# A change to a kernel

A Trainium2 kernel in raw Bass. Each change is traced through the code before it is run; then its result is given, and at the end why.

## The inputs

From the reference program:

~~~python
D_MODEL = 1024
BATCH = 1
SEQ = 512
DEPTH = 2
GRID_W = 64
CTX_LEN = 256
N_MOD = 9
D_FF = 2816
MACARON = 0.5
A_HEADS = 8
QK_NOPE = 64
QK_ROPE = 32
V_DIM = 64
Q_RANK = 384
KV_RANK = 256
A_WIDTH = A_HEADS * V_DIM
ATTN_SCALE = 1.0 / math.sqrt(QK_NOPE + QK_ROPE)
ROPE_BASE = 10000.0
Q_BLOCK = 128
CHUNK = 128
B_GROUPS = 4
B_GROUP_CH = 128
B_WIDTH = B_GROUPS * B_GROUP_CH
OFF_KV = Q_RANK
OFF_KR = Q_RANK + KV_RANK
OFF_B = OFF_KR + QK_ROPE
IN_E = OFF_B + 2 * B_WIDTH
CONV_W = 31
LN_EPS = 1e-5
RMS_EPS = 1e-6
ALPHA = (2 * DEPTH) ** 0.25
BETA = (8 * DEPTH) ** -0.25
N_EVEN = (DEPTH + 1) // 2
N_ODD = DEPTH // 2
_first_inputs = first_inputs
_narrow_inputs = first_inputs
DEPTH_2 = 1
GLA_HEADS = 4
GLA_DK = 128
GLA_DV = 128
GLA_RANK = 16
GLA_TAU = 16.0
GLA_CHUNK = 16
DIL_PATTERNS = ((128, 1), (512, 4), (2048, 16))
DIL_GROUPS = 3
DIL_HEADS = 4
DIL_DH = 128
DIL_BLOCK = 128
N_GROUPS = 4
EXPERTS_PER_GROUP = 8
N_EXPERTS = N_GROUPS * EXPERTS_PER_GROUP
TOP_K = 2
def setup_inputs(seed=0):
    out = dict(first_inputs(seed))
    for name, value in second_inputs(seed + 1).items():
        if name != "x":
            out[name + "_2"] = value
    return out
def setup_inputs(seed=0):
    import zlib
    import numpy as np
    out = dict(_drawn_inputs(seed))
    spreads = {}
    factors = {'gla_out_norm_g_2': 3.579,
     'dil_q_norm_g_2': 8.0,
     'dil_k_norm_g_2': 8.0,
     'b_branch_gate_2': 8.0,
     'b_router_group_2': 6.793,
     'b_router_expert_2': 6.36,
     'norm2_g_2': 2.827}
    for name, (base, spread) in spreads.items():
        noise = np.random.default_rng([zlib.crc32(name.encode()), seed]).standard_normal(out[name].shape)
        drawn = base * np.exp(spread * noise) if base else spread * noise
        out[name] = jnp.asarray(drawn.astype(out[name].dtype))
    for name, factor in factors.items():
        out[name] = (out[name] * factor).astype(out[name].dtype)
    return out
~~~

## The kernel

This version passes the check below. Parts that the changes do not touch are left out, as marked.

~~~python
import math
from contextlib import ExitStack
import concourse.bass as bass
from concourse import mybir
P = 128
ACT = mybir.ActivationFunctionType
ALU = mybir.AluOpType
AXX = mybir.AxisListType.X
F32 = mybir.dt.float32
F32R = mybir.dt.float32r
U32 = mybir.dt.uint32
I32 = mybir.dt.int32
D = 1024
KD = D // P
S = 512
C = 256
T0 = S + C
ST = S // P
# ... lines 19 to 25 left out
HEADS = 8
NOPE, ROPE, VD = 64, 32, 64
# ... lines 28 to 33 left out
GH = 4
# ... lines 35 to 37 left out
GROUPS = 3
# ... lines 39 to 48 left out
COLUMN = {}
# ... lines 50 to 56 left out
    def sem(self, name):
        s = self.nc.alloc_semaphore(name)
        self.stage_sems.append(s)
        return s
# ... lines 61 to 65 left out
    def __init__(self, layer, first, count, conds, early=False):
        self.layer, self.first, self.count, self.conds, self.early = layer, first, count, conds, early
# ... lines 68 to 87 left out
    def __init__(self, ring, landed):
        self.ring, self.landed = ring, landed
        self.sections, self.total, self.issued, self.taken, self.entered = [], 0, 0, 0, 0
        self.used = {}
    def plan(self, bodies, tail, source, per=SLOTS):
# ... lines 93 to 110 left out
        for n, (base, per, bodies, tail, _) in enumerate(self.sections):
# ... lines 112 to 133 left out
        base, per, bodies, tail, _ = self.sections[self.entered - 1]
# ... lines 135 to 176 left out
        kk = 2 * (r - KD)
# ... lines 178 to 251 left out
        sb = lambda n, shape, dt=F32: st.enter_context(nc.sbuf_tensor(n, shape, dt))
# ... lines 253 to 256 left out
        sem = lambda n: k.sem(f"ld_{n}")
# ... lines 258 to 261 left out
        s_hi, s_lo, s_done, s_xt, s_xa, s_xd, s_row, s_gate, s_cols, s_ch, s_pad = (
            sem("w_hi"), sem("w_lo"), sem("products"), sem("x_turned"), sem("x_copied_act"), sem("x_copied_dve"), sem("mod_rows"),
            sem("gate_rows"), sem("mod_columns"), sem("chain"), sem("cond_padded"))
# ... lines 265 to 421 left out
def ffn_stage(k, name, l, s, idx, segments, extra=None, norm=None, gate=None):
# ... lines 423 to 428 left out
    with ExitStack() as st:
        sb = lambda n, shape, dt: st.enter_context(nc.sbuf_tensor(f"{name}_{n}", shape, dt))
# ... lines 431 to 434 left out
        sem = lambda n: k.sem(f"{name}_{n}")
# ... lines 436 to 439 left out
        s_acc, s_col, s_ch, s_sum = sem("modulation_sums"), sem("modulation_columns"), sem("chain"), sem("x_sum")
# ... lines 441 to 447 left out
        G, U, Y = k.PS[0:2], k.PS[2:4], k.PS[0:2]
# ... lines 449 to 615 left out
            def scaled(kk):
                if norm:
                    dve.tensor_tensor(k.X[:, kk, 0:T], k.X[:, kk, 0:T], k.rstd[:, 0:T], ALU.mult).then_inc(s_nrm, 1)
# ... lines 619 to 656 left out
    def __init__(self, k):
        self.sem = {n: [k.sem(f"norm_{n}{u}") for u in range(2)] for n in STEPS}
        self.chain, self.cols, self.rescaled, self.kept = (k.sem(f"norm_{n}") for n in ("chain", "columns", "rescaled", "kept"))
        self.done = {n: 0 for n in STEPS}
        self.norms, self.n_kept, self.n = 0, 0, [0]
class Boundary:
    def __init__(self, k, st, name, ledger, columns, bufs, operand, keeps=True, **changed):
        sb = lambda n: st.enter_context(k.nc.sbuf_tensor(f"{name}_{n}", [P, KD], F32))
        self.k, self.ledger, self.gain, self.shift, self.source = k, ledger, *columns, k.X
        self.h_hi, self.h_lo = operand
        self.R, self.ssq, self.sq, self.z = bufs
        self.A, self.B, self.AG, self.AB = (sb(n) for n in ("scale", "shift", "alpha_gain", "alpha_shift"))
        self.base = dict(ledger.done)
        for n, count in STEPS.items():
            ledger.done[n] += changed.get(n, count)
        ledger.norms += 1
        self.nth = ledger.norms
        self.kept_before = ledger.n_kept
        ledger.n_kept += KD if keeps else 0
    def wait(self, eng, what, n, u):
        eng.wait_ge(self.ledger.sem[what][u], self.base[what] + n)
# ... lines 678 to 686 left out
    def sums(self, u):
        x = self.k.PS[2 * u + 1]
        return x[:, 512:512 + HALF], x[:, 512 + HALF:1024]
# ... lines 690 to 704 left out
    def act_root(self, act, u, nth=0):
        R = self.R[:, self.half(u)]
        self.wait(act, "rs", nth + 1, u)
        self.inc(act.activation(R, R, ACT.Ln), "root", u)
        self.wait(act, "root", 2 * nth + 1, u)
        self.inc(act.activation(R, R, ACT.Exp, scale=-0.5), "root", u)
# ... lines 711 to 720 left out
    def dve_centre(self, dve, u, kk):
        if kk == 0:
            self.wait(dve, "mean", 1, u)
            self.wait_added(dve, KD, u)
        self.inc(dve.scalar_tensor_tensor(self.x(u, kk), self.sums(u)[0], -1.0 / D, self.x(u, kk), ALU.mult, ALU.add), "centred", u)
# ... lines 726 to 732 left out
        self.inc(dve.tensor_scalar(self.R[:, self.half(u)], self.sums(u)[1], 1.0 / D, LN_EPS, ALU.mult, ALU.add), "rs", u)
# ... lines 734 to 761 left out
    def pool_keep(self, pool, kk):
        pool.wait_ge(self.ledger.rescaled, self.kept_before + kk + 1)
        pool.tensor_scalar(self.k.X[:, kk, 0:S], self.k.X[:, kk, 0:S], self.AB[:, kk:kk + 1], 0.0, ALU.add, ALU.add).then_inc(self.ledger.kept, 1)
# ... lines 765 to 772 left out
    def wait_kept(self, eng):
        eng.wait_ge(self.ledger.kept, self.kept_before + KD)
class Modulated(Boundary):
    def __init__(self, k, st, name, ledger, l, idx, ln, bufs, operand, bias=None):
        super().__init__(k, st, name, ledger, [k.col[:, COLUMN[n] + ln:COLUMN[n] + ln + KD] for n in ("ln_g", "ln_b")], bufs, operand)
        self.mod, self.idx, self.bias = k.mod[l], idx, bias
# ... lines 779 to 781 left out
        shift, scale = self.mod[:, 0, j:j + 8], self.mod[:, 0, j + 8:j + 16]
# ... lines 783 to 791 left out
class Activated(Boundary):
    def __init__(self, k, st, name, ledger, columns, bufs, operand):
        super().__init__(k, st, name, ledger, columns, bufs, operand, keeps=False, added=0, tiles=0)
        self.source = self.finished = None
# ... lines 796 to 802 left out
        for kk in range(KD):
# ... lines 804 to 813 left out
        self.inc(dve.tensor_scalar(self.R[:, self.half(u)], self.variance(u), 1.0 / D, LN_EPS, ALU.mult, ALU.add), "rs", u)
# ... lines 815 to 820 left out
        self.inc(dve.tensor_tensor(self.z[:, kk % 4, :], self.x(u, kk), self.R[:, self.half(u)], ALU.mult), "scaled", u)
# ... lines 822 to 830 left out
class Twice(Boundary):
    def __init__(self, k, st, name, ledger, columns, second_gain, bufs, operand):
        super().__init__(k, st, name, ledger, columns, bufs, operand, squared=2 * KD, var=2, rs=2, root=4, scaled=2 * KD)
        self.second_gain = second_gain
    def columns(self, dve):
        dve.sem_inc(self.ledger.cols, 1)
    def dve_normal(self, dve, u, kk):
        if kk == 0:
            self.wait(dve, "root", 2, u)
# ... lines 840 to 846 left out
    def act_square_again(self, act, u, kk):
        if kk == 0:
            self.wait(act, "acc", KD - 1, u)
        self.wait(act, "scaled", kk + 1, u)
        self.inc(act.activation(self.sq[:, kk, :], self.x(u, kk), ACT.Square, bias=self.shift[:, kk:kk + 1]), "squared", u)
    def pe_var_again(self, pe, u):
        for kk in range(KD):
            self.wait(pe, "squared", KD + kk + 1, u)
            ins = pe.matmul(self.sums(u)[0], self.k.ones[:], self.sq[:, kk, :], start=kk == 0, stop=kk == KD - 1)
        self.inc(ins, "var", u)
    def dve_rs_again(self, dve, u):
        self.wait(dve, "var", 2, u)
        self.inc(dve.tensor_scalar(self.R[:, self.half(u)], self.sums(u)[0], 1.0 / D, RMS_EPS, ALU.mult, ALU.add), "rs", u)
    def dve_scale(self, dve, u, kk):
        if kk == 0:
            self.wait(dve, "root", 4, u)
        self.slot_free(dve, u, kk)
        self.inc(dve.scalar_tensor_tensor(self.z[:, kk % 4, :], self.x(u, kk), self.shift[:, kk:kk + 1], self.R[:, self.half(u)],
                                          ALU.add, ALU.mult), "scaled", u)
    def act_hi(self, act, u, kk):
        self.wait(act, "scaled", KD + kk + 1, u)
        self.inc(act.activation(self.h_hi[:, kk, self.half(u)], self.z[:, kk % 4, :], ACT.Copy, scale=self.second_gain(kk)), "hi", u)
    def dve_lo(self, dve, u, kk):
        self.wait(dve, "hi", kk + 1, u)
# ... lines 871 to 880 stand in the diff
class Opening:
# ... lines 882 to 900 left out
class Ffn(Opening):
    def __init__(self, k, st, name, l, s, idx, extra, bufs, base):
# ... lines 903 to 907 left out
        sem = lambda n: k.sem(f"{name}_{n}")
        (self.s_hi, self.s_lo, self.s_mod, self.s_xhi, self.s_xlo, self.s_tile, self.s_silu, self.s_mul, self.s_fhi, self.s_flo, self.s_scaled,
         self.s_add) = (sem("weights_hi"), sem("weights_lo"), sem("modulated"), sem("h_hi"), sem("h_lo"), sem("tiles"), sem("silu"),
                        sem("product"), sem("hidden_hi"), sem("hidden_lo"), sem("scaled"), sem("added"))
        self.s_nrm, self.s_xn, self.s_acc, self.s_col, self.s_ch, self.s_sum = (
            sem("x_scaled"), sem("x_normed"), sem("modulation_sums"), sem("modulation_columns"), sem("chain"), sem("x_sum"))
        self.n = [0]
        self.cols = k.PS[3][:, T0:T0 + 144].rearrange("p (m w) -> p m w", w=2)
        self.loads = 2 + FGS * self.per + len(group_loads(FREST, extra))
# ... lines 917 to 928 left out
    def sync(self, sp):
        def used(first, n):
# ... lines 931 to 938 left out
        before = sum(extras_of(n, self.extra)[:steps[0]])
# ... lines 940 to 955 left out
    def pe_chunk(self, pe, i, n, c, x_ready=None):
        k = self.k
        G, U, Y = k.PS[0:2], k.PS[2:4], k.PS[0:2]
# ... lines 959 to 1089 left out
        before = sum(extras_of(n, self.extra)[:c])
# ... lines 1091 to 1126 left out
        first = self.extra.first
# ... lines 1128 to 1134 left out
    def __init__(self, k, st, name, source, bufs, base):
        self.k, self.source, self.base = k, source, base
        self.x_hi, self.x_lo, self.w_hi, self.w_lo = bufs
        sem = lambda n: k.sem(f"{name}_{n}")
        self.s_xhi, self.s_xlo, self.s_hi, self.s_lo = sem("x_hi"), sem("x_lo"), sem("weights_hi"), sem("weights_lo")
        self.loads = 4
# ... lines 1141 to 1173 left out
        for kk in range(KD):
# ... lines 1175 to 1203 left out
    def __init__(self, k, st, name, bufs, base, Y, out, tmp, diag):
        self.k, self.base, self.Y, self.out, self.tmp, self.diag = k, base, Y, out, tmp, diag
        self.h_hi, self.h_lo, self.w_hi, self.w_lo = bufs
        sem = lambda n: k.sem(f"{name}_{n}")
        self.s_hi, self.s_lo, self.s_tile, self.s_gate, self.s_value, self.s_edges = (
            sem("weights_hi"), sem("weights_lo"), sem("tiles"), sem("gates"), sem("values"), sem("edges"))
        self.s_diag, self.s_tap, self.s_acc, self.s_out = sem("diagonals"), sem("taps"), sem("sums"), sem("convolved")
        self.loads = 8
        self.bias, self.wdw, self.bdw = (norm_columns(k, n) for n in ("o_b_pw1", "o_w_dw", "o_b_dw"))
        self.n_acc = 0
        self.first_diag = [sum(ON_PE[:m]) for m in range(KD + 1)]
        self.n_diag = 0
# ... lines 1216 to 1300 left out
        pair = (2 * q, 2 * q + 1)
# ... lines 1302 to 1345 left out
    def __init__(self, k, st, name, bufs, spare, base):
        self.k, self.base, self.spare = k, base, spare
        self.h_hi, self.h_lo, self.w_hi, self.w_lo = bufs
        sem = lambda n: k.sem(f"{name}_{n}")
        self.s_hi, self.s_lo = ([sem(f"{n}{c}") for c in range(4)] for n in ("weights_hi", "weights_lo"))
        self.loads = 4
        self.order = [[2 * c + b for c in self.ORDER[u] for b in range(2)] for u in range(2)]
# ... lines 1353 to 1392 left out
    def __init__(self, k, st, name, bufs, base, out):
        self.k, self.base, self.out = k, base, out
        self.h_hi, self.h_lo, self.w_hi, self.w_lo = bufs
        sem = lambda n: k.sem(f"{name}_{n}")
        self.s_hi, self.s_lo, self.s_tile, self.s_out = sem("weights_hi"), sem("weights_lo"), sem("tiles"), sem("gates")
        self.loads = 2
# ... lines 1399 to 1412 left out
def centre_and_square(dve, nb, u, during=lambda kk: None):
    for kk in range(KD):
# ... lines 1415 to 1419 left out
def scale_and_split(dve, nb, u, during=lambda kk: None):
    nb.dve_scale(dve, u, 0)
    for kk in range(KD):
# ... lines 1423 to 1426 left out
class Crossing:
    def __init__(self, nb, gate, order, bank, following, first=0, done=None, free=(4, 6), sums=(3, 4, 1), adds=None):
        self.nb, self.gate, self.order, self.bank, self.following, self.first = nb, gate, order, bank, following, first
        self.done, self.free = first if done is None else done, free
        self.mean_at, self.var_tile, self.var_at = sums
        self.adds = adds or dict(mean=[0], centre={4: [1]}, var=[2, 3], sweep={0: [4], 1: [5], 2: [6], 4: [7]})
# ... lines 1433 to 1444 left out
    def pool_sums(self, pool):
        for u in range(2):
            for j in range(1, KD - 1):
                self.nb.pool_sum(pool, u, self.order[u], j)
    def pool_keeps(self, pool):
        for kk in range(KD):
            self.nb.pool_keep(pool, kk)
    def pool(self, pool):
        self.pool_sums(pool)
        self.pool_keeps(pool)
    def act(self, act):
        nb, following = self.nb, self.following
        for kk in range(KD):
# ... lines 1458 to 1461 left out
        for kk in range(KD):
# ... lines 1463 to 1466 left out
        for kk in range(KD):
            nb.act_square(act, 1, kk)
        nb.act_root(act, 1)
        for kk in range(KD):
            nb.act_hi(act, 1, kk)
    def dve_add(self, dve, u, x):
        nb, m = self.nb, self.order[u][x]
# ... lines 1474 to 1493 left out
    def dve(self, dve, prepare=lambda: None):
        self.dve_first_half(dve, prepare)
        scale_and_split(dve, self.nb, 0, lambda kk: self.second(dve, self.adds["sweep"].get(kk, ())))
        self.following.dve_lo(dve, 0, 1, FG)
        self.second(dve, self.adds.get("late", ()))
        centre_and_square(dve, self.nb, 1)
        self.nb.dve_rs(dve, 1)
        scale_and_split(dve, self.nb, 1)
    def dve_keep(self, dve, c):
        if c in (2, 3, 4, 5):
            self.nb.dve_rescale(dve, 2 * (c - 2))
            self.nb.dve_rescale(dve, 2 * (c - 2) + 1)
        if c == FG:
            self.nb.wait_kept(dve)
class CrossingTwice(Crossing):
    def pe_head(self, pe):
        nb = self.nb
# ... lines 1511 to 1518 left out
    def act(self, act):
        nb, following = self.nb, self.following
        for kk in range(KD):
# ... lines 1522 to 1525 left out
        for kk in range(KD):
# ... lines 1527 to 1530 left out
        for kk in range(KD):
            nb.act_hi(act, 0, kk)
            nb.act_square(act, 1, kk)
        nb.act_root(act, 1)
        for kk in range(KD):
            nb.act_square_again(act, 1, kk)
        nb.act_root(act, 1, 1)
        for kk in range(KD):
            nb.act_hi(act, 1, kk)
    def dve(self, dve, prepare=lambda: None):
        nb, following = self.nb, self.following
        self.dve_first_half(dve, prepare)
        for kk in range(KD):
            nb.dve_normal(dve, 0, kk)
# ... lines 1545 to 1554 stand in the diff
        nb.dve_rs(dve, 1)
        for kk in range(KD):
# ... lines 1557 to 1559 left out
class Activation(Crossing):
    def __init__(self, nb, following, after):
        self.nb, self.following, self.after, self.order = nb, following, after, [list(range(KD))] * 2
# ... lines 1563 to 1573 left out
    def pool(self, pool):
        for j in range(1, KD - 1):
            for u in range(2):
                self.nb.pool_sum(pool, u, self.order[u], j)
    def act(self, act):
        nb = self.nb
        for kk in range(KD):
            nb.act_square(act, 0, kk)
        nb.act_root(act, 0)
        for kk in range(KD):
            nb.act_hi(act, 0, kk)
        self.following.act_chunk(act, 2)
        for kk in range(KD):
# ... lines 1587 to 1589 left out
        for kk in range(KD):
            nb.act_hi(act, 1, kk)
    def dve(self, dve):
        nb, after = self.nb, self.after
        nb.dve_last_sum(dve, 0, self.order[0])
        nb.dve_last_sum(dve, 1, self.order[1])
        for kk in range(KD):
            nb.dve_centre(dve, 0, kk)
        nb.dve_rs(dve, 0)
        self.following.chunk_lo(dve, 0)
        scale_and_split(dve, nb, 0)
        self.following.chunk_lo(dve, 2)
        def early(at):
            return lambda kk: [after.dve_add(dve, 0, x) for x in at.get(kk, ())]
        centre_and_square(dve, nb, 1, early({3: (0, 1), 7: (2,)}))
        nb.dve_rs(dve, 1)
        self.following.chunk_lo(dve, 3)
        after.dve_add(dve, 0, 3)
        scale_and_split(dve, nb, 1, early({1: (4,), 5: (5,)}))
ON_PE = (10, 10, 11, 11, 11, 11, 12, 12)
def trunk(k, room, operand, gates):
    nc, W = k.nc, k.weights
    with ExitStack() as st:
        sb = lambda n, shape, dt=F32: st.enter_context(nc.sbuf_tensor(f"trunk_{n}", shape, dt))
# ... lines 1614 to 1618 left out
        ledger = Ledger(k)
# ... lines 1620 to 1629 left out
        n12 = Twice(k, st, "n12", ledger, (of_col("ln_g", 40), of_col("ln_b", 40)), norm_columns(k, "norm1_g_2"), norm_bufs, operand)
        with ExitStack() as hidden:
            f_hi, f_lo = (hidden.enter_context(nc.sbuf_tensor(f"trunk_{n}", [P, FG, S], F32R)) for n in ("hidden_hi", "hidden_lo"))
        with ExitStack() as convolved:
            conv_out = convolved.enter_context(nc.sbuf_tensor("trunk_convolved", [P, KD, S], F32))
            spare = [convolved.enter_context(nc.sbuf_tensor(f"trunk_spare{i}", [P, SLOT], F32R)) for i in range(2)]
# ... lines 1636 to 1656 left out
        to_last = CrossingTwice(n12, gate(1, 2), by_tail, n12.bank, last,
# ... lines 1658 to 1664 left out
        def _(pool):
# ... lines 1666 to 1669 left out
            to_conv.pool_sums(pool)
            for kk in range(KD):
# ... lines 1672 to 1679 stand in the diff
            out.pe_rest(pe, n01, lambda u, x, kk: to_one.pe_in_tail(pe, u, x, kk))
            to_one.pe_head(pe)
# ... lines 1682 to 1732 left out
        def _(dve):
# ... lines 1734 to 1749 left out
            def through(stage, before, over):
# ... lines 1751 to 1753 left out
                stage.dve_group(dve, FGS, FREST, tail=True)
# ... lines 1755 to 1763 left out
            n10.wait_kept(dve)
# ... lines 1765 to 1770 stand in the diff
    if m > 1:
        dve.wait_ge(done, m - 1)
    before = k.X[:, 0, 0:T] if m == 1 else k.x_sum[:, 0:T]
    dve.tensor_tensor(k.x_sum[:, 0:T], before, k.X[:, m, 0:T], ALU.add).then_inc(done, 1)
class Job:
    def __init__(self, pe, act=None, dve=None, chunk=None):
        self.pe, self.act, self.dve, self.chunk = pe, act, dve, chunk
class InputNorm:
    def __init__(self, k, st, segments, z, squares, idx):
        sb = lambda n, shape: st.enter_context(k.nc.sbuf_tensor(f"n00_{n}", shape, F32))
        self.k, self.segments, self.z, self.idx = k, segments, z, idx
        self.sq, self.ssq, self.R = *squares, sb("rstd", [P, T0])
        self.A, self.B = sb("scale", [P, 2, KD]), sb("shift", [P, 2, KD])
        self.AG, self.AB = sb("alpha_gain", [P, KD]), sb("alpha_shift", [P, KD])
        sem = lambda n: k.sem(f"n00_{n}")
        (self.s_mean, self.s_cen, self.s_sq, self.s_var, self.s_rs, self.s_root, self.s_cols, self.s_z, self.s_rescaled, self.s_chain,
         self.s_acc) = (
            sem("mean"), sem("centred"), sem("squared"), sem("var"), sem("rs"), sem("root"), sem("columns"), sem("scaled"), sem("rescaled"),
            sem("chain"), sem("square_sums"))
        self.mu, self.var = k.PS[0][:, 0:T0], k.PS[1][:, 0:T0]
# ... lines 1791 to 1793 left out
    def pe(self, pe):
# ... lines 1795 to 1798 left out
        for kk in range(KD):
            pe.wait_ge(self.s_sq, kk + 1)
# ... lines 1801 to 1807 left out
    def act(self, act):
        for kk in range(KD):
# ... lines 1810 to 1813 left out
            act.activation(self.sq[:, kk % 2, :], self.k.X[:, kk, :], ACT.Square).then_inc(self.s_sq, 1)
# ... lines 1815 to 1823 left out
    def dve_columns(self, dve):
        n = [0]
        link = lambda ins: chained(dve, self.s_chain, n, ins)
        gain, shift = (self.k.col[:, COLUMN[x]:COLUMN[x] + KD] for x in ("ln_g", "ln_b"))
# ... lines 1828 to 1836 left out
    def dve_centre(self, dve):
        dve.wait_ge(self.s_mean, 1)
        for kk in range(KD):
            dve.scalar_tensor_tensor(self.k.X[:, kk, :], self.mu, -1.0 / D, self.k.X[:, kk, :], ALU.mult, ALU.add).then_inc(self.s_cen, 1)
            if 2 <= kk <= self.BY_DVE:
                self.dve_square_sum(dve, kk - 1)
        dve.wait_ge(self.s_var, KD)
        dve.tensor_scalar(self.R[:], self.var, 1.0 / D, LN_EPS, ALU.mult, ALU.add).then_inc(self.s_rs, 1)
# ... lines 1845 to 1865 left out
    def pool_keep(self, pool, s):
        pool.wait_ge(self.s_cols, 1)
        pool.wait_ge(s.x_lo, len(self.steps()))
        for kk in range(KD):
            x = self.k.X[:, kk, 0:S]
            pool.tensor_tensor(x, x, self.R[:, 0:S], ALU.mult).then_inc(self.s_rescaled, 1)
            pool.wait_ge(self.s_rescaled, kk + 1)
            pool.tensor_scalar(x, x, self.AG[:, kk:kk + 1], self.AB[:, kk:kk + 1], ALU.mult, ALU.add)
class Parts:
# ... lines 1875 to 1967 left out
    def product(self, chunk, m, source=0, first=False, width=S):
# ... lines 1969 to 1971 left out
        def pe_part(pe, bank, s):
            for kk in range(kt):
                self.wait_chunk(pe, s, chunk, kk)
                if first and source == 0 and self.loads:
# ... lines 1976 to 1980 left out
                ins = split_product(pe, bank, hi[:, kk, m * P:(m + 1) * P], lo[:, kk, m * P:(m + 1) * P],
# ... lines 1982 to 1988 stand in the diff
    by_dve = [j for j, job in enumerate(jobs) if job.dve]
# ... lines 1990 to 1992 left out
    with ExitStack() as st:
# ... lines 1994 to 1997 left out
        if parts:
            s.x_hi, s.x_lo, s.w_hi, s.w_lo = sem("x_hi"), sem("x_lo"), sem("w_hi"), sem("w_lo")
            s.x_loads = [sem(f"x_load{n}") for n in range(len(parts.loads) // 2)]
# ... lines 2001 to 2048 left out
        def _(pe):
            if loads and pe_needs_loads:
                pe.wait_ge(s.load, 16 * len(loads))
# ... lines 2052 to 2057 left out
            if norm:
                norm.pe(pe)
# ... lines 2060 to 2065 stand in the diff
        def _(act):
            if parts:
                chunk_hi(act, 0)
                if norm:
                    chunk_hi(act, 1)
# ... lines 2071 to 2081 stand in the diff
                after(act, chunk_hi, j)
        @block.vector
        def _(dve):
            if parts:
# ... lines 2086 to 2088 left out
                if norm:
                    norm.dve_centre(dve)
                    chunk_lo(dve, 1)
                if not parts.ready:
# ... lines 2093 to 2098 stand in the diff
                dve_first(dve, s)
            for j, job in enumerate(jobs):
# ... lines 2101 to 2146 left out
def even_mixer(k, room):
    nc, a = k.nc, k.a
    BOTH = [(0, 0, S), (1, S, C)]
    with ExitStack() as st:
# ... lines 2151 to 2165 left out
        with ExitStack() as inner:
# ... lines 2167 to 2169 left out
            stats, mv, rs = sb("sgu_st", [P, ST, 6]), sb("sgu_mv", [P, ST, 2]), sb("sgu_rs", [P, ST])
# ... lines 2171 to 2178 left out
            def norm_job(x, squares, rstd, kt, n, width, gain, after):
# ... lines 2180 to 2185 left out
                def root(act, bank, s):
                    s.link_act(act, act.activation(rstd[:], bank[:, 0:n], ACT.Ln, scale=1.0 / width, bias=k.rms_eps[:]))
                    return act.activation(rstd[:], rstd[:], ACT.Exp, scale=-0.5)
# ... lines 2189 to 2245 left out
        AB = room[:, 0:KD * S].rearrange("p (k t) -> p k t", k=KD)
# ... lines 2247 to 2347 left out
def latent_attention(k, QT, KT, V, AB, P_hi, P_lo):
# ... lines 2349 to 2351 left out
    with ExitStack() as st:
# ... lines 2353 to 2450 left out
        def _(act):
            def expo(n):
# ... lines 2453 to 2456 left out
                act.activation(Pr(n), k.PS[n % 2][:, 0:T0], ACT.Exp, bias=neg[:, n % 8:n % 8 + 1], scale=ATTN_SCALE,
                               accum_out=rs[:, n % 8:n % 8 + 1]).then_inc(s_exp, 1)
            def norm(n):
                act.wait_ge(s_ri, n + 1)
                act.activation(Pr(n), Pr(n), ACT.Copy, scale=ri[:, n % 8:n % 8 + 1]).then_inc(s_pa, 1)
# ... lines 2462 to 2486 left out
def second_block(k, room, out, stop):
    nc = k.nc
    k.h_dram = [nc.dram_tensor(f"normed_input{i}", (P, KD, S), F32R).ap() for i in range(2)]
    with ExitStack() as st:
        R, OG = (room[:, at:at + GH * S].rearrange("p (h t) -> p h t", h=GH) for at in (0, GH * S))
        with ExitStack() as early:
            alibi_room = early.enter_context(nc.sbuf_tensor("alibi_room", [P, 2 * KD * S], F32))
        with ExitStack() as inner:
            operand = [inner.enter_context(nc.sbuf_tensor(f"operand_{n}", [P, KD, S], F32R)) for n in ("hi", "lo")]
            trunk(k, room, operand, R)
# ... lines 2497 to 2503 stand in the diff
            sb = lambda n: inner.enter_context(nc.sbuf_tensor(n, [P, GROUPS, GH, S], F32))
            more_q = inner.enter_context(nc.sbuf_tensor("dil_q", [P, GROUPS * GH - 5, S], F32))
            key = sb("dil_k")
# ... lines 2507 to 2513 stand in the diff
        k.renew_semaphores()
# ... lines 2515 to 2519 left out
class Decays:
    LEVELS = (2, 4, 8)
    def __init__(self, sb):
        N = GH * NCH
        self.one = sb("decay_of_chunk", [P, N])
        self.before = {g: sb(f"decay_before_in_{g}", [P, N]) for g in self.LEVELS}
        self.behind = {g: sb(f"decay_behind_in_{g}", [P, N]) for g in self.LEVELS}
        self.whole = {g: sb(f"decay_of_{g}", [P, N // g]) for g in self.LEVELS}
# ... lines 2528 to 2530 left out
    def dve_products(self, dve, link, Z):
# ... lines 2532 to 2538 left out
        for g in self.LEVELS[1:]:
            half = self.whole[g // 2][:].rearrange("p (n u) -> p n u", u=2)
            spread = lambda u: half[:, :, u:u + 1].broadcast_to([P, GH * NCH // g, g // 2])
            before, behind = ([cut(x[m], g) for m in (g // 2, g)] for x in (self.before, self.behind))
            dve.tensor_copy(before[1][:, :, 0, :], before[0][:, :, 0, :])
            dve.tensor_copy(behind[1][:, :, 1, :], behind[0][:, :, 1, :])
            dve.tensor_tensor(before[1][:, :, 1, :], before[0][:, :, 1, :], spread(0), ALU.mult)
            dve.tensor_tensor(behind[1][:, :, 0, :], behind[0][:, :, 0, :], spread(1), ALU.mult)
            link(dve.tensor_tensor(self.whole[g][:], half[:, :, 0], half[:, :, 1], ALU.mult))
    def of(self, x, h, g, u):
        part = x[:, h * NCH:(h + 1) * NCH].rearrange("p (n u c) -> p n u c", u=2, c=g)[:, :, u, :]
# ... lines 2550 to 2556 stand in the diff
        Q, K, V = sb("gq", [P, GH, S]), sb("gk", [P, GH, S]), sb("gv", [P, ST, S])
        Z, KE = sb("gz", [P, GH, S]), sb("gk_to_end", [P, GH, S])
        q_quad, k_quad = sb("gq_quads", [P, GH, HALF]), sb("gk_quads", [P, GH, HALF])
        q_pair, k_pair = (k.X[:, at:at + GH, S:] for at in (0, GH))
        LR, WA, reset = sb("glr", [P, S]), sb("gwa", [P, S]), sb("reset", [P, S])
        masks = sb("chunk_masks", [P, 2, P])
        decays = Decays(sb)
        E = OG
        s_kept = k.sem("h_kept")
        with ExitStack() as inner:
            parts = Parts(k, inner, "g_in", ready=operand)
# ... lines 2568 to 2634 left out
            jobs += parts.token_jobs(lambda t: None, lambda t: lambda act, bank, s: act.activation(V[:, t, :], bank[:, 0:S], ACT.Copy))
            product_stage(k, "g_in", jobs, used=[0, 1, 5], parts=parts, pe_needs_loads=False,
                          dve_first=lambda dve, s: decays.dve_prepare(dve),
                          dve_last=lambda dve, s: dve.wait_ge(s_kept, 32),
# ... lines 2639 to 2664 stand in the diff
        heads = lambda x, t: x[:, :, tok(t)]
        @block.tensor
        def _(pe):
# ... lines 2668 to 2673 left out
            def first(n):
# ... lines 2675 to 2677 left out
                near, far = A(n)[:, 0:P], A(n)[:, P:2 * P]
# ... lines 2679 to 2684 left out
                pe.matmul(far[0:64, 64:128], k_quad[:, h, at], q_quad[:, h, at], start=True, stop=True).then_inc(s_att, 1)
                if t < ST - 1:
# ... lines 2687 to 2689 left out
                    pe.matmul(KV(n), KET[:, t, h * P:(h + 1) * P], V[:, t, h * P:(h + 1) * P], start=True, stop=True).then_inc(s_kv, 1)
            def second(n):
# ... lines 2692 to 2695 left out
                v = V[:, t, h * P:(h + 1) * P]
# ... lines 2697 to 2699 left out
                    pe.wait_ge(s_st, GH * (t - 1) + h + 1)
                    ins = pe.matmul(O(n), SS[:, h, t % 2, :], q_tile[:, h, tok(t)], start=False, stop=True)
# ... lines 2702 to 2710 stand in the diff
            for n in range(N):
                t, h = divmod(n, GH)
# ... lines 2713 to 2717 left out
                if h == 1 and t:
                    sums(t - 1)
            sums(ST - 1)
        @block.scalar
        def _(act):
# ... lines 2723 to 2725 left out
            def square(t):
                act.wait_ge(s_oc, GH * t + GH)
# ... lines 2728 to 2739 stand in the diff
                if h == 1 and t + 1 < ST - 1:
                    turned(t + 1)
                act.wait_ge(s_o, n + 1)
# ... lines 2743 to 2765 stand in the diff
                if n >= 3:
                    dve.wait_ge(s_o, n - 2)
                dve.tensor_tensor(AT[:, n % 3, :, :], A(n).rearrange("p (w q) -> p w q", w=2), masks[:], ALU.mult).then_inc(s_mask, 1)
                if t < ST - 1:
                    dve.wait_ge(s_kv, n + 1)
                    if t:
                        dve.wait_ge(s_st, n - GH + 1)
                        dve.wait_ge(s_o, n - GH + 1)
                        ins = dve.scalar_tensor_tensor(SS[:, h, (t + 1) % 2, :], SS[:, h, t % 2, :], of_tile[:, h * ST + t:h * ST + t + 1], KV(n),
                                                       ALU.mult, ALU.add)
                    else:
                        ins = dve.tensor_copy(SS[:, h, 1, :], KV(n))
# ... lines 2778 to 2790 stand in the diff
        sb = lambda n, shape: st.enter_context(nc.sbuf_tensor(n, shape, F32))
        parts = Parts(k, st, "d_in", ready=operand)
        spare = k.X[:, :, S:].rearrange("p (n u) t -> p n u t", u=2)
        sq = lambda i: spare[:, i % 2, :, :]
        rms = lambda i: spare[:, 2 + i % 2, :, :]
        by_halves = lambda x: x.rearrange("p (u t) -> p u t", u=2)
        jobs, summed, scaled = [], [], []
# ... lines 2798 to 2807 left out
        def norm(i, g, m, dst, gain, projected):
# ... lines 2809 to 2823 left out
            def root(act, bank, s):
                if nth >= 2:
                    act.wait_ge(s.dve, s.dves_before(scaled[nth - 2]))
                s.link(act, act.activation(rms(nth), by_halves(bank[:, 0:S]), ACT.Ln, scale=1.0 / P, bias=k.rms_eps[:]))
                return act.activation(rms(nth), rms(nth), ACT.Exp, scale=-0.5)
            def scale(dve, bank, s):
# ... lines 2830 to 2833 left out
        for g in range(GROUPS):
            for dst, name in ((dil["q"], "dil_q_norm_g_2"), (dil["k"], "dil_k_norm_g_2")):
                for m in range(4):
# ... lines 2837 to 2842 left out
                    pending = now
# ... lines 2844 to 2850 stand in the diff
    N = GH * ST
# ... lines 2852 to 2855 left out
    with ExitStack() as st:
        sb = lambda n, shape: st.enter_context(nc.sbuf_tensor(n, shape, F32))
        bias = shared[:, 0:ALIBI].rearrange("p (g h t) -> p g h t", g=GROUPS, h=GH)
        SC, PT = sb("dil_scores", [P, 3, 10 * P]), sb("dil_turned", [P, 2, 10 * P])
        mx, neg, rs, ri, rqs = sb("dmx", [P, 3]), sb("dneg", [P, 3]), sb("drs", [P, 3]), sb("dri", [P, 3]), sb("drq", [P, GROUPS * GH * ST])
        sem = lambda n: k.sem(f"ds_{n}")
        s_root, s_rq, s_sc, s_bias, s_mx, s_nm, s_exp, s_ri, s_p, s_t, s_c, s_o, s_oc = (
            sem("root"), sem("rq"), sem("scores"), sem("biased"), sem("max"), sem("negmax"), sem("exp"), sem("rinv"), sem("probs"),
# ... lines 2864 to 2867 left out
        def _(sp):
            for h in range(GH):
                sp.dma_start(bias[:, :, h, :], k.a["k_alibi"].rearrange("g h p c -> h p g c")[h]).then_inc(s_alibi[h], 16)
# ... lines 2871 to 3019 left out
def mixture(k, MX, out):
# ... lines 3021 to 3023 left out
    with ExitStack() as st:
        sb = lambda n, shape, dt=F32: st.enter_context(nc.sbuf_tensor(n, shape, dt))
        XR = sb("x_rows", [P, ST, D])
# ... lines 3027 to 3315 left out
def experts(k, XR, XG, pairs, ids, tokens, gates, last_gates, out):
    nc = k.nc
    raw, landed = k.raw, k.raw_landed
    with ExitStack() as st:
# ... lines 3320 to 3346 left out
        XP, G, U, Y, HP = k.PS[0], k.PS[1][:, 0:512], k.PS[1][:, 512:1024], k.PS[2], k.PS[3][:, 0:512]
# ... lines 3348 to 3646 left out
def build(nc, a, out, stop=None):
# ... lines 3648 to 3660 left out
    with ExitStack() as st:
# ... lines 3662 to 3673 left out
        landed = [st.enter_context(nc.semaphore(f"weights_landed{i}")) for i in range(SLOTS)]
# ... lines 3675 to 3685 left out
        room = st.enter_context(nc.sbuf_tensor("room", [P, KD * (S + 2 * PAD)], F32))
# ... lines 3687 to 3741 left out
~~~

## The check

Each version is built for the chip and then run in the instruction-level simulator with its race detector on. The run must end, and the outputs must be finite and agree with the reference within bounds. A version can fail by a data race, a semaphore race, a deadlock, NaN or inf, wrong values, a read of memory that it has not written, or a refusal by the build. The simulator fills memory that was never written with NaN and refuses most reads of bytes that still belong to an earlier tile.

## Change 1, to the kernel above

~~~diff
--- before.py
+++ after.py
@@ -871,10 +871,11 @@
         at = self.half(u)
         self.inc(dve.scalar_tensor_tensor(self.h_lo[:, kk, at], self.z[:, kk % 4, :], self.second_gain(kk), self.h_hi[:, kk, at].bitcast(F32),
                                           ALU.mult, ALU.subtract), "lo", u)
-    def pool_keep(self, pool, kk):
-        if kk == 0:
-            self.wait(pool, "scaled", 2 * KD, 1)
-        pool.tensor_scalar(self.k.X[:, kk, 0:S], self.k.X[:, kk, 0:S], self.shift[:, kk:kk + 1], 0.0, ALU.add, ALU.add).then_inc(self.ledger.kept, 1)
+    def dve_keep(self, dve):
+        self.wait(dve, "scaled", 2 * KD, 1)
+        for kk in range(KD):
+            dve.tensor_scalar(self.k.X[:, kk, 0:S], self.k.X[:, kk, 0:S], self.shift[:, kk:kk + 1], None, ALU.add).then_inc(self.ledger.kept, 1)
+        self.wait_kept(dve)
 HALF = S // 2
 TAIL = (3, 0, 1, 2)
 ORDER = ((0, 1, 2, 3), (1, 2, 3, 0))
@@ -1545,10 +1546,12 @@
             self.second(dve, self.adds["sweep"].get(kk, ()))
         self.second(dve, self.adds["late"])
         nb.dve_rs_again(dve, 0)
-        for kk in range(KD):
+        for kk in range(4):
             nb.dve_centre(dve, 1, kk)
         following.dve_lo(dve, 0, 1, FG)
         def squares(kk):
+            if kk + 4 < KD:
+                nb.dve_centre(dve, 1, kk + 4)
             if kk >= 1:
                 nb.dve_square_sum(dve, 1, kk)
         scale_and_split(dve, nb, 0, squares)
@@ -1672,8 +1675,7 @@
                 n10.pool_rescale(pool, kk)
             to_back.pool(pool)
             to_three.pool(pool)
-            to_last.pool(pool)
-            n12.wait_kept(pool)
+            to_last.pool_sums(pool)
         @block.tensor
         def _(pe):
             out.pe_first(pe, n01)
@@ -1765,6 +1767,7 @@
             to_back.dve(dve)
             to_three.dve(dve, lambda: n11.columns(dve))
             through(three, to_three, to_last)
+            n12.dve_keep(dve)
         W.skip(at[-1] - at[0])
 def running_sum(dve, k, T, m, wait_tile, done):
     wait_tile(m)
@@ -1982,7 +1985,7 @@
                                     x_hi[:, kk, :], x_lo[:, kk, :], self.halves(width), kk == 0, kk == kt - 1)
             return ins
         return pe_part
-def product_stage(k, name, jobs, used=(), pool=None, dve_first=None, dve_last=None, loads=(), pe_needs_loads=True, parts=None, later_loads=()):
+def product_stage(k, name, jobs, used=(), pool=None, dve_first=None, dve_last=None, loads=(), pe_needs_loads=True, parts=None, later_loads=(), tail=None):
     nc = k.nc
     banks = 4
     by_act = [j for j, job in enumerate(jobs) if job.act]
@@ -2060,6 +2063,8 @@
             s.bank_free, s.bank = bank_free, lambda j: k.PS[j % banks]
             for j, job in enumerate(jobs):
                 bank_free(pe, j)
+                if tail and j == 1:
+                    tail.pe_banks_free(pe)
                 s.now = j
                 job.pe(pe, k.PS[j % banks], s).then_inc(s.out, 1)
         @block.scalar
@@ -2071,11 +2076,17 @@
                     norm.act(act)
                 if not parts.ready:
                     tiles_hi(act)
+                if tail:
+                    tail.act_logs(act)
                 if not norm:
                     chunk_hi(act, 1)
+                if tail:
+                    tail.act_roots(act)
                 if parts.ready:
                     tiles_hi(act)
             for j, job in enumerate(jobs):
+                if tail and j == 0:
+                    act.wait_ge(tail.s_done, ST)
                 if job.act:
                     act.wait_ge(s.out, j + 1)
                     job.act(act, k.PS[j % banks], s).then_inc(s.act, 1)
@@ -2093,6 +2104,8 @@
                     tiles_lo(dve)
                 if not norm:
                     chunk_lo(dve, 1)
+                if tail:
+                    tail.dve(dve)
                 if parts.ready:
                     tiles_lo(dve)
             if dve_first:
@@ -2497,7 +2510,8 @@
             if stop == 3:
                 return stop_here(k)
             k.renew_semaphores()
-            linear_attention(k, operand, R, OG)
+            tail = ScanTail(k, OG)
+            linear_attention(k, operand, R, OG, tail)
             if stop == 5:
                 return stop_here(k)
             OA = k.X[:, :, S:].rearrange("p (h u) t -> p h u t", u=2)
@@ -2507,7 +2521,7 @@
             by_head = lambda x, n: [x[:, i, :] for i in range(n)]
             dil = dict(q=by_head(R, GH) + [k.x_sum[:, 0:S]] + by_head(more_q, GROUPS * GH - 5),
                        k=by_head(key[:].rearrange("p g h t -> p (g h) t"), GROUPS * GH), v=sb("dil_v"))
-            dilated_projection(k, operand, dil)
+            dilated_projection(k, operand, dil, tail)
             dilated_scores(k, dil, alibi_room, OA)
         MX = room[:, 0:KD * S].rearrange("p (k t) -> p k t", k=KD)
         merge_branches(k, OG, OA, MX)
@@ -2550,7 +2564,7 @@
         return part.unsqueeze(3).broadcast_to([P, NCH // (2 * g), g, GC])
     def every(self, x, h):
         return x[:, h * NCH:(h + 1) * NCH].unsqueeze(2).broadcast_to([P, NCH, GC])
-def linear_attention(k, operand, R, OG):
+def linear_attention(k, operand, R, OG, tail):
     nc, a = k.nc, k.a
     with ExitStack() as st:
         sb = lambda n, shape: st.enter_context(nc.sbuf_tensor(n, shape, F32))
@@ -2639,26 +2653,56 @@
                           loads=[(WA[0:GC, :], a["w_gla_a2_2"][0]), (reset[:], a["k_reset"]),
                                  (masks[:], a["k_chunk_masks"].rearrange("w p q -> p w q"))],
                           later_loads=[(kept.bitcast(F32), part[:].bitcast(F32), s_kept) for kept, part in zip(k.h_dram, operand)])
-        gla_scan(k, dict(near=(Q, K), behind=KE, pair=(q_pair, k_pair), quad=(q_quad, k_quad), tile=(Z, E)), V, decays.whole[8], masks, R, OG)
-def gla_scan(k, parts, V, of_tile, masks, R, OG):
+        gla_scan(k, dict(near=(Q, K), behind=KE, pair=(q_pair, k_pair), quad=(q_quad, k_quad), tile=(Z, E)), V, decays.whole[8], masks, R, OG, tail)
+class ScanTail:
+    def __init__(self, k, OG):
+        self.k, self.first, self.OG = k, None, OG
+        self.s_sum, self.s_ln, self.s_exp, self.s_gated, self.s_done = (k.sem(f"gs_{n}") for n in ("sums", "logs", "roots", "gated", "scaled"))
+    def rs(self, t):
+        return self.first[:, t] if t < 2 else self.k.X[:, GH * (t - 2):GH * (t - 1), S:S + P]
+    def sums(self, t):
+        return self.k.PS[1 if t == ST - 1 else 3][:, 0:GH * P]
+    def act_log(self, act, t):
+        act.wait_ge(self.s_sum, ST if t >= 2 else t + 1)
+        act.activation(self.rs(t), self.sums(t).rearrange("p (h t) -> p h t", t=P), ACT.Ln, scale=1.0 / P, bias=self.k.rms_eps[:]).then_inc(self.s_ln, 1)
+    def act_root(self, act, t):
+        act.wait_ge(self.s_ln, t + 1)
+        act.activation(self.rs(t), self.rs(t), ACT.Exp, scale=-0.5).then_inc(self.s_exp, 1)
+    def dve_scaled(self, dve, t):
+        out = self.OG[:, :, t * P:(t + 1) * P]
+        dve.wait_ge(self.s_exp, t + 1)
+        dve.wait_ge(self.s_gated, t + 1)
+        dve.tensor_tensor(out, out, self.rs(t), ALU.mult).then_inc(self.s_done, 1)
+    def act_logs(self, act):
+        for t in (ST - 2, ST - 1):
+            self.act_log(act, t)
+    def act_roots(self, act):
+        for t in (ST - 2, ST - 1):
+            self.act_root(act, t)
+    def dve(self, dve):
+        for t in (ST - 2, ST - 1):
+            self.dve_scaled(dve, t)
+        dve.wait_ge(self.s_done, ST)
+    def pe_banks_free(self, pe):
+        pe.wait_ge(self.s_ln, ST)
+def gla_scan(k, parts, V, of_tile, masks, R, OG, tail):
     nc = k.nc
     N = ST * GH
     gain = norm_columns(k, "gla_out_norm_g_2")(0)
     with ExitStack() as st:
         sb = lambda n, shape: st.enter_context(nc.sbuf_tensor(f"gs_{n}", shape, F32))
         KET, AT, SS = sb("k_to_end_turned", [P, ST - 1, S]), sb("att", [P, 3, 2, P]), sb("states", [P, GH, 2, P])
-        sq, rs = sb("squares", [P, 2, GH, P]), sb("root", [P, ST, GH, P])
+        sq = sb("squares", [P, 2, GH, P])
+        tail.first = sb("first_roots", [P, 2, GH, P])
         sem = lambda n: k.sem(f"gs_{n}")
         s_turn, s_ket, s_att, s_mask, s_kv, s_st, s_o, s_oc = (
             sem("turned"), sem("turned_copied"), sem("att"), sem("masked"), sem("kv"), sem("states"), sem("out"), sem("copied"))
-        s_sq, s_sum, s_ln, s_exp, s_gated, s_done = (
-            sem("squared"), sem("sums"), sem("logs"), sem("roots"), sem("gated"), sem("scaled"))
+        s_sq, s_sum, s_ln, s_gated = sem("squared"), tail.s_sum, tail.s_ln, tail.s_gated
         block = st.enter_context(nc.Block())
         A = lambda n: k.PS[0][:, 512 * (n % 2):512 * (n % 2) + 2 * P]
         KV = lambda n: k.PS[1][:, 512 * (n % 2):512 * (n % 2) + P]
         TURN = k.PS[3][:, 512:1024]
         O = lambda n: k.PS[2][:, 512 * (n % 2):512 * (n % 2) + P]
-        SUM = k.PS[3][:, 0:GH * P]
         tok = lambda t: slice(t * P, (t + 1) * P)
         (q_near, k_near), behind, (q_pair, k_pair), (q_quad, k_quad), (q_tile, k_tile) = (
             parts[n] for n in ("near", "behind", "pair", "quad", "tile"))
@@ -2702,9 +2746,9 @@
                 ins.then_inc(s_o, 1)
             def sums(t):
                 pe.wait_ge(s_sq, t + 1)
-                if t:
+                if 0 < t < ST - 1:
                     pe.wait_ge(s_ln, t)
-                pe.matmul(SUM, k.ones[:], sq[:, t % 2, :, :].rearrange("p h t -> p (h t)"), start=True, stop=True).then_inc(s_sum, 1)
+                pe.matmul(tail.sums(t), k.ones[:], sq[:, t % 2, :, :].rearrange("p h t -> p (h t)"), start=True, stop=True).then_inc(s_sum, 1)
             turn(0)
             first(0)
             first(1)
@@ -2728,12 +2772,6 @@
                 if t >= 2:
                     act.wait_ge(s_sum, t - 1)
                 act.activation(sq[:, t % 2, :, :], heads(OG, t), ACT.Square).then_inc(s_sq, 1)
-            def log(t):
-                act.wait_ge(s_sum, t + 1)
-                act.activation(rs[:, t, :, :].rearrange("p h t -> p (h t)"), SUM, ACT.Ln, scale=1.0 / P, bias=k.rms_eps[:]).then_inc(s_ln, 1)
-            def root(t):
-                act.wait_ge(s_ln, t + 1)
-                act.activation(rs[:, t, :, :], rs[:, t, :, :], ACT.Exp, scale=-0.5).then_inc(s_exp, 1)
             turned(0)
             for n in range(N):
                 t, h = divmod(n, GH)
@@ -2743,23 +2781,16 @@
                 act.activation(OG[:, h, tok(t)], O(n), ACT.Copy).then_inc(s_oc, 1)
                 if h == GH - 1:
                     square(t)
-                if h == 2 and t:
-                    log(t - 1)
+                if h == 2 and 0 < t < ST - 1:
+                    tail.act_log(act, t - 1)
                 if n == GH * (ST - 1) - 1:
-                    root(0)
-                    root(1)
-            log(ST - 1)
-            root(ST - 2)
-            root(ST - 1)
+                    tail.act_root(act, 0)
+                    tail.act_root(act, 1)
         @block.vector
         def _(dve):
             def gated(t):
                 dve.wait_ge(s_sq, t + 1)
                 dve.scalar_tensor_tensor(heads(OG, t), heads(OG, t), gain, heads(R, t), ALU.mult, ALU.mult).then_inc(s_gated, 1)
-            def scaled(t):
-                dve.wait_ge(s_exp, t + 1)
-                dve.wait_ge(s_gated, t + 1)
-                dve.tensor_tensor(heads(OG, t), heads(OG, t), rs[:, t, :, :], ALU.mult).then_inc(s_done, 1)
             for n in range(N):
                 t, h = divmod(n, GH)
                 dve.wait_ge(s_att, n + 1)
@@ -2778,13 +2809,11 @@
                     ins.then_inc(s_st, 1)
                 if h == 2 and t:
                     gated(t - 1)
-            scaled(0)
-            scaled(1)
+            tail.dve_scaled(dve, 0)
+            tail.dve_scaled(dve, 1)
             gated(ST - 1)
-            scaled(ST - 2)
-            scaled(ST - 1)
-            dve.wait_ge(s_done, ST)
-def dilated_projection(k, operand, dil):
+            dve.wait_ge(s_gated, ST)
+def dilated_projection(k, operand, dil, tail):
     nc, a = k.nc, k.a
     w = a["w_in_2"][0]
     with ExitStack() as st:
@@ -2844,7 +2873,7 @@
                     i += 1
             jobs += parts.token_jobs(lambda t, g=g: lambda dve, bank, s: dve.tensor_copy(dil["v"][:, g, t, :], bank[:, 0:S]))
         norm(*pending)
-        product_stage(k, "d_in", jobs, used=[0, 4, 6, 10, 12, 16], parts=parts)
+        product_stage(k, "d_in", jobs, used=[0, 4, 6, 10, 12, 16], parts=parts, tail=tail)
 ALIBI = GROUPS * GH * S
 def dilated_scores(k, dil, shared, OA):
     nc = k.nc
~~~

### Trace

1. Hunks in order.
   - `Twice.pool_keep` becomes `dve_keep` (X columns 0:S, semaphore `kept`).
   - `CrossingTwice.dve` emits four centres of half 1 early and four inside `squares`.
   - The trunk's Pool runs `to_last.pool_sums` only. Its DVE ends with `n12.dve_keep`.
   - `product_stage` gains `tail`: a PE wait at j == 1, ACT logs, roots and a wait, and a DVE part.
   - `second_block` builds `ScanTail(k, OG)` after `k.renew_semaphores()` and passes it to both stages.
   - `ScanTail` holds five semaphores. Its roots sit in `first` (tiles 0, 1) or in `k.X[..., S:S+P]` (tiles 2, 3), and its sums in PS[3] or PS[1].
   - `gla_scan` loses the logs, roots and scalings of tiles 2 and 3.

2. Keep on DVE: is X still being read when it is rewritten? `self.wait(dve, "scaled", 2 * KD, 1)` asks for 16 increments on half 1. The scale loop follows root 4, which follows `var` 2, which follows every second square by ACT on that half. Half 0 went through the same chain earlier in the DVE stream, and its `dve_lo` waits follow `act_hi`, which waits on `scaled`. The deleted Pool code began from this same wait. The instruction's operands are SBUF fp32 with a [P,1] scalar, legal for DVE. Its second scalar is `None` with no second op, a form that no other printed line uses; the Trainium skill does not say how the builder treats it.

3. Could `kept` now be met by different increments? The norm before it, n11, is counted by Pool and n12's eight by DVE, so the wait is for `kept_before + KD`. Pool's n11 increments must be ordered before DVE's. `Crossing.dve_keep` has `self.nb.wait_kept(dve)` at c == FG, and the trunk prints `n10.wait_kept(dve)`. The call inside `through` is left out, but `through(three, to_three, to_last)` hands it that crossing. The total is still eight, because `Twice` leaves `keeps=True`. Pool's removed `n12.wait_kept(pool)` guarded Pool's own end; `dve_keep` ends in the equivalent wait on DVE.

4. Delayed centres: can ACT and DVE deadlock? ACT alternates `act_hi(act, 0, kk)` and `act_square(act, 1, kk)`. Squares 0 to 3 need centres 1 to 4, all issued before `scale_and_split`. Trip kk=0 issues centre 4; kk=1 issues centre 5, then `dve_square_sum(1, 1)`; kk=3 issues centre 7; trips 4 to 7 issue none. The square sum in trip kk needs square kk, hence centre kk, issued in trip kk-4 or earlier, and hi kk, hence scale kk, as in the old order. Square 4 is first awaited in trip 4, and its centre came out in trip 0. The order is free of a cycle.

5. Do later centres meet a PE write in their bank? They read `sums(1)[0]`, in PS[3] columns 512 onward. The first variance of half 1 needs all its squares, so all eight centres come before it. The rest of the PE head is left out. No printed line puts a writer there while these centres still read it.

6. Scan sums. `sums(2)` runs at n = 13. It writes PS[3][0:512] after `pe.wait_ge(s_ln, 2)`, and logs 0 and 1 run at n = 6 and 10 under `0 < t < ST - 1`. So s_ln reaches 2 with no need of log 2. `sums(3)` skips that wait and writes PS[1][0:512], the bank of KV for even n. Is KV(10) still being read by DVE? KV stops at n = 11, and `second(15)` waits `s_st, GH * (t - 1) + h + 1` = 8+3+1 = 12, so all twelve state updates have finished. That closes the bank conflict. Its input is sq slot 1, rewritten by `square(3)` only after `s_sum >= 2`.

7. Scan end on DVE. `dve_scaled(0)` and `(1)` need s_exp 1 and 2, which ACT provides after n = 11, and s_gated 1 and 2, provided at n = 6 and 10. Then `gated(3)` and `dve.wait_ge(s_gated, ST)` follow. R is fully read by then, which matters because `dil["q"]` takes R next. `first` dies with the scan, and only t < 2 uses it.

8. Tail roots: what else lies in X from column S? rs(2) covers channels 0–3 and rs(3) channels 4–7, columns 512 to 639. They overlay q_pair and k_pair, which PE reads before `sums(3)`. ACT's logs wait `s_sum >= 4`, so those reads are over. In d_in the same bytes are `sq(i)` (channels 0–3) and `rms(i)` (channels 4–7). Could job 0 or 1 overwrite a root before the scaling reads it? ACT holds at `act.wait_ge(tail.s_done, ST)` at j == 0 before any job. DVE's jobs come after `tail.dve`, ending in the same wait. s_done is two from the scan and two here: four.

9. PSUM in d_in: job 0 writes PS[0], job 1 PS[1], job 3 PS[3]. `tail.pe_banks_free(pe)` at j == 1 waits s_ln 4, after both logs have read PS[3] and PS[1]. Job 0 does not touch those banks through its printed argument.

10. Cycle check in d_in. ACT runs chunk 0, logs (needing only s_sum 4), chunk 1, roots, tiles, then the s_done wait. DVE runs chunks 0 and 1, waits s_exp 3 then 4 and s_gated 3 then 4, scales, and goes on. ACT's roots precede its wait on DVE, and PE's job 1 needs only the logs. No engine waits backwards. Shapes agree: [P,4,128] for OG, root and the rearranged sums.

11. Semaphore lifetime: the printed `second_block` lines renew before `ScanTail` and not again until after `dilated_scores`. The names `gs_sums` to `gs_scaled` are no longer made inside `gla_scan`, so none is doubled. SBUF shrinks by 4 KiB in the scan.

12. Forecast: a pass. The riskiest new access is ACT writing rs(2) and rs(3) into X bytes that d_in's `sq` and `rms` reuse, closed by `act.wait_ge(tail.s_done, ST)`. Next is `sums(3)` in KV's bank, closed by the s_st wait of 12. The remaining risks are the unprinted body of `through` and the `None` scalar.

Verdict before the run: it passes the check (chance of passing: 82 in 100).

### Result

The version passed the check. It also gave the right result on a Trainium2 chip.

## Why change 1 passed

A near version failed with a data race:

~~~text
RaceCondition: Single-core race (core 0)
WRITE(X) without proper synchronization with prior op READ(X) which is DVE instruction #2306, but this WRITE is only synchronized with DVE instructions through #2304.
Prior Instruction I-21814 : DVE TensorTensor wait:S[gs_gated]>=3 out=[dt.float32@room_set+2304:[[4336, 128], [512, 4], [1, 128]]] in=[dt.float32@room_set+2304:[[4336, 128], [512, 4], [1, 128]], dt.float32@X_set+512:[[6144, 128], [768, 4], [1, 128]]] op=AluOpType.mult  update:S[gs_scaled]++1
[cut]
~~~

From that version to this one:

~~~diff
--- before.py
+++ after.py
@@ -2086,4 +2086,6 @@
                     tiles_hi(act)
             for j, job in enumerate(jobs):
+                if tail and j == 0:
+                    act.wait_ge(tail.s_done, ST)
                 if job.act:
                     act.wait_ge(s.out, j + 1)
~~~

The place most easily broken is the pair of deferred roots. `rs(2)` and `rs(3)` sit in `self.k.X[:, GH * (t - 2):GH * (t - 1), S:S + P]`, and in `dilated_projection` the same columns are `spare`, from which `sq` and `rms` are cut. DVE reads them in `dve_scaled`, while the next stage's jobs overwrite them. DVE's own jobs come after `tail.dve`, but ACT has a separate queue and its job only waits `act.wait_ge(s.out, j + 1)`, which says nothing of the scaling.

The line that orders them is `act.wait_ge(tail.s_done, ST)` at `j == 0`. Two increments come from the scan and two from `tail.dve`, so four means that every root has been read.

The near version lacked only those two lines. Its message names DVE #2306, a multiply waiting `gs_gated` >= 3 and reading `X_set+512` over four channels: `dve_scaled` for tile 2, reading `rs(2)`. The offending write was synchronised with DVE only through #2304. Its instruction is cut off; it is likely ACT's first square into `sq(0)`, whose lines are left out.

The rule comes from the code and is confirmed by the message; the architecture page states it as well: engines run in parallel and synchronise only through semaphores. This version also gave the right result on a chip; the near version on a chip is not run.

The trace in hindsight. The forecast was right. Step 8 decided it: it asked whether job 0 or 1 could overwrite a root before the scaling reads it, and closed that with the very line the near version lacks. The recounts hold: logs at n = 6 and 10, s_st 12 from `GH * (t - 1) + h + 1`, s_done two plus two, and 4 KiB saved by the smaller root buffer.

The result settles the `None` scalar of step 2, which builds and runs. It also settles two steps that leaned on left-out lines: step 3 on the body of `through`, and step 5 on the rest of the PE head.

To carry over. When the end of one stage is deferred into the next and its temporaries lie in a buffer that the next stage reuses, check every engine that writes those bytes there for a wait on the deferred reader's completion; a wait on the matmul output does not order it unless that matmul itself waited for something that comes after the reader.
